# A change to a kernel

A Trainium2 kernel in Tile for eight cores. Each change is traced through the code before it is run; then its result is given, and at the end why.

## The inputs

From the reference program:

~~~python
D_MODEL = 1024
BATCH = 1
SEQ = 512
DEPTH = 1
ATTN_HEADS = 8
HEAD_DIM = 64
ATTN_WIDTH = ATTN_HEADS * HEAD_DIM
IDX_HEADS = 8
IDX_DIM = 64
TOPK_MAX = 256
Q_BLOCK = 128
POOL_WINDOWS = (2, 4, 8, 16)
POOL_GROUPS = len(POOL_WINDOWS)
POOL_WIDTH = D_MODEL - ATTN_WIDTH
POOL_GROUP_DIM = POOL_WIDTH // POOL_GROUPS
REL_BUCKETS = 32
REL_MAX_DIST = 128
N_GROUPS = 4
EXPERTS_PER_GROUP = 8
N_EXPERTS = N_GROUPS * EXPERTS_PER_GROUP
TOP_K_INNER = 2
D_EXPERT = 256
LN_EPS = 1e-5
DEEPNORM_ALPHA = (2 * DEPTH) ** 0.25
DEEPNORM_BETA = (8 * DEPTH) ** -0.25
Q_OFF = 0
K_OFF = Q_OFF + ATTN_WIDTH
V_OFF = K_OFF + ATTN_WIDTH
IQ_OFF = V_OFF + ATTN_WIDTH
IK_OFF = IQ_OFF + IDX_HEADS * IDX_DIM
IW_OFF = IK_OFF + IDX_DIM
P_OFF = IW_OFF + IDX_HEADS
IN_WIDTH = P_OFF + POOL_WIDTH
kernel_name = 'hybrid_dsa_pool_hmoe_deepnorm'
_drawn_inputs = setup_float32
def setup_float32(seed: int = 0) -> dict:
    key = jax.random.key(0)
    ks = jax.random.split(key, 17)
    nrm = lambda k, shape, s: jax.random.normal(k, shape, jnp.float32) * s
    col_scale = jnp.ones((IN_WIDTH,), jnp.float32).at[V_OFF:IQ_OFF].set(DEEPNORM_BETA)
    return {
        'x': nrm(ks[0], (BATCH, SEQ, D_MODEL), 1.0),
        'w_in': nrm(ks[1], (DEPTH, D_MODEL, IN_WIDTH), D_MODEL ** -0.5) * col_scale,
        'w_pool': nrm(ks[2], (DEPTH, POOL_GROUPS, POOL_GROUP_DIM, POOL_GROUP_DIM), POOL_GROUP_DIM ** -0.5),
        'pool_scale': 1.0 + nrm(ks[3], (DEPTH, POOL_WIDTH), 0.05),
        'w_out': nrm(ks[4], (DEPTH, D_MODEL, D_MODEL), D_MODEL ** -0.5) * DEEPNORM_BETA,
        'rel_bias': nrm(ks[5], (REL_BUCKETS, ATTN_HEADS), 0.5),
        'ln1_g': 1.0 + nrm(ks[6], (DEPTH, D_MODEL), 0.05),
        'ln1_b': nrm(ks[7], (DEPTH, D_MODEL), 0.02),
        'w_r1': nrm(ks[8], (DEPTH, D_MODEL, N_GROUPS), D_MODEL ** -0.5),
        'b_r1': nrm(ks[9], (DEPTH, N_GROUPS), 0.01),
        'w_r2': nrm(ks[10], (DEPTH, D_MODEL, N_EXPERTS), D_MODEL ** -0.5),
        'b_r2': nrm(ks[11], (DEPTH, N_EXPERTS), 0.01),
        'w_gate': nrm(ks[12], (DEPTH, N_EXPERTS, D_MODEL, D_EXPERT), D_MODEL ** -0.5),
        'w_up': nrm(ks[13], (DEPTH, N_EXPERTS, D_MODEL, D_EXPERT), D_MODEL ** -0.5),
        'w_down': nrm(ks[14], (DEPTH, N_EXPERTS, D_EXPERT, D_MODEL), D_EXPERT ** -0.5) * DEEPNORM_BETA,
        'ln2_g': 1.0 + nrm(ks[15], (DEPTH, D_MODEL), 0.05),
        'ln2_b': nrm(ks[16], (DEPTH, D_MODEL), 0.02),
    }
def setup_float32(seed=0):
    import zlib
    import numpy as np
    out = dict(_drawn_inputs(seed))
    spreads = {}
    factors = {'pool_scale': 3.225, 'rel_bias': 2.778, 'b_r1': 29.891, 'b_r2': 8.0, 'ln2_b': 2.861}
    for name, (base, spread) in spreads.items():
        noise = np.random.default_rng([zlib.crc32(name.encode()), seed]).standard_normal(out[name].shape)
        drawn = base * np.exp(spread * noise) if base else spread * noise
        out[name] = __import__('jax').numpy.asarray(drawn.astype(out[name].dtype))
    for name, factor in factors.items():
        out[name] = (out[name] * factor).astype(out[name].dtype)
    return out
def setup_inputs():
    return {k: jnp.asarray(v).astype(jnp.bfloat16) for k, v in setup_float32(0).items()}
~~~

## The kernel

This version passes the check below.

~~~python
import math
from statistics import NormalDist
import ml_dtypes
import numpy as np
import concourse.bass as bass
from concourse import mybir
from concourse.libnrt import PhysicalAddress, get_dma_mask_from_physical, logical_to_physical_core_id
F = mybir.ActivationFunctionType
A = mybir.AluOpType
X = mybir.AxisListType.X
BF = mybir.dt.bfloat16
F32 = mybir.dt.float32
U32 = mybir.dt.uint32
I32 = mybir.dt.int32
ENG = mybir.EngineType
NEG = -1.0e30
LOW = -(2.0 ** 127)
ALPHA = 2.0 ** 0.25
EPS = 1e-5
GROUP = [list(range(8))]
CAP = 64
NIT = 4
def input_shard_spec():
    c = ("core_a", "core_b", "hbm")
    return {
        "x": (None, c, None),
        "w_gate": (None, c, None, None),
        "w_up": (None, c, None, None),
        "w_down": (None, c, None, None),
    }
def _rel_bucket(n):
    n = np.maximum(n, 0)
    nf = np.maximum(n, 1).astype(np.float32)
    large = 16 + (np.log(nf / np.float32(16)) / np.float32(math.log(8.0)) * np.float32(16)).astype(np.int32)
    large = np.minimum(large, 31)
    return np.where(n < 16, n, large)
def _consts():
    bf = ml_dtypes.bfloat16
    ident = np.eye(128, dtype=np.float32)
    jrev = np.zeros((128, 128), np.float32)
    dup = np.zeros((128, 128), np.float32)
    for a in range(2):
        for i in range(64):
            jrev[a * 64 + 63 - i, a * 64 + i] = 1.0
            dup[a * 64 + i, i] = dup[a * 64 + i, 64 + i] = 1.0
    strict = np.triu(np.ones((128, 128), np.float32), 1)
    strict -= 4096.0 * ident
    quad = np.tile(np.eye(32, dtype=np.float32), (4, 4)) / 1024.0
    sel = np.zeros((128, 2, 32), np.float32)
    for p in range(128):
        for h in range(2):
            sel[p, h, h * 16 + p % 16] = 1.0
    cbf = np.concatenate([jrev, strict, quad, sel.reshape(128, 64)], axis=1).astype(bf)
    m = np.arange(1024)
    dist = 511 - m
    oh = np.zeros((33, 1024), np.float32)
    b = _rel_bucket(dist)
    for i in range(1024):
        oh[b[i] if dist[i] >= 0 else 32, i] = 1.0
        if dist[i] >= 0:
            oh[31, i] -= 1.0
    band = np.zeros((8, 128, 3, 128), np.float32)
    row = np.zeros((8, 128, 27), np.float32)
    nd = NormalDist()
    for r in range(8):
        w = (2, 4, 8, 16)[r // 2]
        for o in range(128):
            for kind in range(3):
                cnt = min(o + 1, w) if kind == 0 else w
                for s in range(o - cnt + 1, o + 1):
                    if kind < 2 and s >= 0:
                        band[r, s, kind, o] += 1.0 / cnt
                    if kind == 2 and s < 0:
                        band[r, 128 + s, kind, o] += 1.0 / cnt
                if kind < 2:
                    band[r, o, kind, o] -= 1.0
        for i in range(128):
            q = 64 * r + i % 64
            row[r, i, 26] = q
            n = q + 1
            row[r, i, 10:26] = np.arange(16)
            if n <= 128:
                row[r, i, 0:4] = (0.0, 0.0, -1.0e29, n)
            else:
                row[r, i, 0:4] = (1.0, nd.inv_cdf(1.0 - 124.0 / n), 0.0, 128.0)
                z = nd.inv_cdf(1.0 - 124.0 / n)
                row[r, i, 4:4 + NIT] = 0.8 * 0.75 ** np.arange(NIT) / (n * nd.pdf(z))
    return (np.concatenate([ident, dup], axis=1).astype(bf), cbf, oh.astype(bf), band.reshape(8, 128, 384).astype(bf),
            row)
def kernel(tc, ins, outs):
    nc = tc.nc
    PE, V, S, G = nc.tensor, nc.vector, nc.scalar, nc.gpsimd
    id_np, cbf_np, oh_np, band_np, row_np = _consts()
    id_d = nc.inline_tensor(id_np, name="id_const")
    cbf_d = nc.inline_tensor(cbf_np, name="cbf_const")
    oh_d = nc.inline_tensor(oh_np, name="oh_const")
    band_d = nc.inline_tensor(band_np, name="band_const")
    row_d = nc.inline_tensor(row_np, name="row_const")
    tab_d = nc.dram_tensor("tab_scratch", [8, 1024], BF)
    win = ins["w_in"][0].rearrange("(k p) n -> p k n", p=128)
    wout = ins["w_out"][0].rearrange("(k p) n -> p k n", p=128)
    xs_in = ins["x"][0]
    out = outs[0][0]
    with tc.sbuf_pool(name="s", bufs=1) as sp, tc.psum_pool(name="p", bufs=1) as pp, tc.manual_schedule(
        engines={ENG.PE, ENG.Activation, ENG.DVE, ENG.SP}
    ):
        def sb(name, shape, dt=BF, tag=None):
            return sp.tile(shape, dt, name=name, tag=tag or name)
        def ps(shape, dt=F32, tag="b"):
            return pp.tile(shape, dt, name="bank", tag=tag, bufs={"b": 3, "L": 4, "w": 1}[tag])
        wz = sb("wz", [128, 512])
        V.memset(wz[:], 0.0)
        p_warm = ps([128, 512], tag="w")
        def warm(n, w=256):
            for _ in range(n * 512 // w):
                PE.matmul(p_warm[:, 0:w], lhsT=wz[:, 0:128], rhs=wz[:, 0:w], start=True, stop=True)
        def fill(n):
            for _ in range(n):
                PE.matmul(p_warm[:, 0:128], lhsT=wz[:, 0:128], rhs=wz[:, 0:128], start=True, stop=True)
        fill(21)
        xin = sb("xin", [64, 1024])
        idd = sb("idd", [128, 256])
        ident = idd[:, 0:128]
        dup = idd[:, 128:256]
        w_ik = sb("w_ik", [128, 8, 72])
        w_iq = sb("w_iq", [128, 8, 512])
        cbf = sb("cbf", [128, 448])
        cf = sb("cf", [128, 72], F32)
        ohc = sb("ohc", [33, 1024])
        rbx = sb("rbx", [33, 8])
        wk = sb("wk", [128, 8, 128])
        wq = sb("wq", [128, 8, 64])
        wvu = sb("wvu", [128, 8, 2, 64])
        caus = sb("caus", [128, 512])
        row = sb("row", [128, 27], F32)
        band = sb("band", [128, 3, 128])
        bias = sb("bias", [128, 4, 256])
        w_o = sb("w_o", [128, 8, 1024])
        xr = sb("xr", [128, 512])
        wpl = sb("wpl", [64, 8, 128])
        pscale = sb("pscale", [128, 4])
        psrow = sb("psrow", [1, 512])
        wr = sb("wr", [128, 2, 4, 40])
        wr1 = sb("wr1", [128, 2, 4, 4])
        wr2 = sb("wr2", [128, 2, 4, 32])
        br = sb("br", [1, 40])
        gb = sb("gb", [1, 2, 1024])
        gq = sb("gq", [128, 2, 256])
        wgu = sb("wgu", [128, 4, 2, 8, 256])
        wd = sb("wd", [128, 4, 2, 1024])
        loads = []
        def load(o, i, depth=3):
            d = nc.sync.dma_start(out=o, in_=i, allow_slow_non_contiguous=True)
            if len(loads) >= depth:
                tc.add_manual_dep(
                    d.ins, loads[-depth].ins.name,
                    mybir.DependencyInfo(mybir.DependencyClass.Sync, mybir.DependencyReason.DATA),
                    reason="bounded queue depth",
                )
            loads.append(d)
            return d
        def gated(d, gate):
            tc.add_manual_dep(
                d.ins, gate.ins.name,
                mybir.DependencyInfo(mybir.DependencyClass.Sync, mybir.DependencyReason.DATA),
                reason="exchange first",
            )
        V.memset(rbx[:], NEG)
        nc.sync.dma_start(out=xin[:], in_=xs_in[:, :])
        S.dma_start(out=idd[:], in_=id_d[:, :])
        load(w_ik[:], win[:, :, 2048:2120])
        load(w_iq[:, :, 0:256], win[:, :, 1536:1792])
        load(w_iq[:, 0:4, 256:512], win[:, 0:4, 1792:2048])
        load(w_iq[:, 4:8, 256:512], win[:, 4:8, 1792:2048])
        S.preload_act_table(F.Exp)
        S.dma_start(out=row[:], in_=row_d[bass.ds(S.partition_id(), 1), :, :].rearrange("o p f -> (o p) f"))
        pid = nc.sync.partition_id()
        jrev = cbf[:, 0:128]
        strict = cbf[:, 128:256]
        iota = cf[:, 0:64]
        thr = cf[:, 64:72]
        ones = sb("ones", [128, 128])
        onesf = sb("onesf", [1, 128], F32)
        pairm = sb("pairm", [128, 128], F32)
        quadm = sb("quadm", [128, 128], F32)
        kpos = sb("kpos", [128, 512], F32, tag="ind")
        G.memset(ones[:], 1.0)
        G.memset(onesf[:], 1.0)
        onec = sb("onec", [128, 1], F32)
        V.memset(onec[:], 1.0)
        halfc = sb("halfc", [128, 1], F32)
        V.memset(halfc[:], 0.5)
        nhalf = sb("nhalf", [128, 1], F32)
        V.memset(nhalf[:], -0.5)
        qblk = sb("qblk", [128, 4, 128])
        iqblk = sb("iqblk", [128, 4, 128])
        G.tensor_copy(xr[0:64, :], xin[:, 0:512])
        G.tensor_copy(xr[64:128, :], xin[:, 512:1024])
        G.memset(iqblk[:], 0.0)
        G.tensor_scalar(pairm[:], dup, 1.0 / 1024.0, None, op0=A.mult)
        G.memset(qblk[:], 0.0)
        G.iota(kpos[:], [[1, 512]], base=0, channel_multiplier=0, allow_small_or_imprecise_dtypes=True)
        epsr = sb("epsr", [1, 2], F32)
        V.memset(epsr[:], 0.0)
        V.memset(epsr[:, 1:2], EPS)
        top2 = sb("top2", [64, 8], F32)
        top1 = sb("top1", [64, 8], F32)
        V.memset(top2[:], 3.0e38)
        V.memset(top1[:], 3.0e38)
        V.memset(br[:], NEG)
        V.memset(wr[:], 0.0)
        xd = sb("xd", [128, 8, 2, 64])
        p_x = ps([128, 8, 64], BF)
        for k in range(8):
            PE.transpose(p_x[:, k, :], xin[:, k * 128:(k + 1) * 128], ident[0:64, 0:64])
        V.tensor_copy(xd[:, :, 0, :], p_x[:])
        xd_done = S.activation(xd[:, :, 1, :], p_x[:], F.Copy)
        S.dma_start(out=ohc[:], in_=oh_d[:, :])
        S.dma_start(out=rbx[0:32, :], in_=ins["rel_bias"][:, :])
        fill(8)
        ikT = sb("ikT", [128, 64])
        xA = sb("xA", [128, 8, 512])
        ikA = sb("ikA", [128, 512])
        ks = sb("ks", [128, 256])
        kA = sb("kA", [128, 8, 256])
        qs = sb("qs", [64, 512])
        qA = sb("qA", [64, 8, 64])
        vs = sb("vs", [128, 4, 64])
        us = sb("us", [128, 4, 64])
        vA = sb("vA", [128, 8, 256])
        pls = sb("pls", [64, 512])
        plA = sb("plA", [64, 8, 64])
        with tc.collective(
            replica_groups=GROUP, shared_outs=[ikA[:], xA[:], kA[:], qA[:], vA[:], plA[:]], sems=6
        ) as cc:
            s_ik, s_x, s_k, s_q, s_v, s_pl = cc.sems
            p_ik = ps([128, 64])
            for a in range(2):
                for k in range(8):
                    PE.matmul(p_ik[a * 64:a * 64 + 64, :], lhsT=w_ik[:, k, 0:64], rhs=xd[:, k, 0, :], start=(k == 0), stop=(k == 7))
            ik_done = V.tensor_copy(ikT[:], p_ik[:])
            pr2 = (pid // 2) * 128
            load(wk[:], win[:, :, bass.ds(pr2 + 512, 128)])
            load(wq[:], win[:, :, bass.ds(pid * 64, 64)])
            load(wvu[:, :, 0, :], win[:, :, bass.ds(pid * 64 + 1024, 64)])
            load(wvu[:, :, 1, :], win[:, :, bass.ds(pid * 64 + 2120, 64)])
            i1 = cc.remote_dma_broadcast_einops(ikA[:].rearrange("p (r f) -> p r f", r=8), ikT[:], remote_sem=s_ik, repeat="R p f -> S p R f")
            i2 = cc.remote_dma_broadcast_einops(
                xA[:].rearrange("p k (r f) -> p k r f", r=8), xd[:, :, 0, :], remote_sem=s_x, repeat="R p k f -> S p k R f")
            G.tensor_scalar(caus[:], kpos[:], row[:, 26:27], NEG, op0=A.is_gt, op1=A.mult)
            fill(8)
            def iq_mm(h, p_iq, k0, k1):
                for k in range(k0, k1):
                    for j in (2 * h, 2 * h + 1):
                        PE.matmul(p_iq[:, j - 2 * h, :], lhsT=w_iq[:, k, j * 128:(j + 1) * 128], rhs=xd[:, k, 0, :], start=(k == 0 and j == 2 * h), stop=(k == 7), skip_group_check=True)
            def iq_copy(h, p_iq):
                jj = slice(2 * h, 2 * h + 2)
                V.tensor_copy(iqblk[0:64, jj, 0:64], p_iq[0:64])
                return V.tensor_copy(iqblk[64:128, jj, 64:128], p_iq[64:128])
            p_iq = [ps([128, 2, 64], tag="L") for _ in range(2)]
            iq_mm(0, p_iq[0], 0, 8)
            iq_done = iq_copy(0, p_iq[0])
            p_iw = ps([128, 8])
            for k in range(8):
                PE.matmul(p_iw[:], lhsT=xd[:, k, :, :].rearrange("p a f -> p (a f)"), rhs=w_ik[:, k, 64:72], start=(k == 0), stop=(k == 7))
            iw = sb("iw", [128, 4], F32)
            for a in range(2):
                pr = slice(a * 64, a * 64 + 64)
                V.tensor_copy(iw[pr, :], p_iw[pr, :].rearrange("p (j a) -> p a j", a=2)[:, a, :])
            wdiag = sb("wdiag", [128, 4, 128])
            V.tensor_tensor(wdiag[:], dup.unsqueeze(1).to_broadcast([128, 4, 128]), iw[:].unsqueeze(2).to_broadcast([128, 4, 128]), op=A.mult)
            iq_mm(1, p_iq[1], 0, 4)
            fill(4)
            cc.wait_inc(s_ik, i1, acquire=[ikA[:]])
            relu = sb("relu", [128, 4, 512])
            def dots(j):
                p_d = ps([128, 512], tag="L")
                PE.matmul(p_d[:], lhsT=iqblk[:, j, :], rhs=ikA[:], start=True, stop=True)
                return p_d
            p_d = [dots(0), dots(1)]
            iq_mm(1, p_iq[1], 4, 8)
            S.activation(relu[:, 0, :], p_d[0][:], F.Relu)
            iq_copy(1, p_iq[1])
            V.tensor_scalar(relu[:, 1, :], p_d[1][:], 0.0, None, op0=A.max)
            tab = sb("tab", [8, 1024])
            p_t = [ps([8, 512]) for _ in range(2)]
            for hf in range(2):
                PE.matmul(p_t[hf][:], lhsT=rbx[:], rhs=ohc[:, hf * 512:(hf + 1) * 512], start=True, stop=True)
            p_d += [dots(2), dots(3)]
            S.activation(relu[:, 2, :], p_d[2][:], F.Relu)
            V.tensor_scalar(relu[:, 3, :], p_d[3][:], 0.0, None, op0=A.max)
            for hf in range(2):
                S.activation(tab[:, hf * 512:(hf + 1) * 512], p_t[hf][:], F.Copy)
            S.dma_start(out=tab_d[:, :], in_=tab[:])
            p_s = ps([128, 512])
            for j in range(4):
                PE.matmul(p_s[:], lhsT=wdiag[:, j, :], rhs=relu[:, j, :], start=(j == 0), stop=False, skip_group_check=True)
            pidP = PE.partition_id()
            st6 = sb("st6", [128, 6], F32)
            mv = sb("mv", [128, 2], F32)
            sig = sb("sig", [128, 1], F32)
            t = sb("t", [128, 1], F32)
            dn = sb("dn", [128, NIT], F32)
            V.bn_stats(st6[:], p_s[:])
            V.bn_aggr(mv[:], st6[:])
            G.tensor_tensor(sig[:], mv[:, 1:2], halfc[:], op=A.pow)
            V.scalar_tensor_tensor(t[:], mv[:, 0:1], row[:, 0:1], row[:, 2:3], op0=A.mult, op1=A.add)
            cc.wait_inc(s_x, i2, acquire=[xA[:]])
            tok4 = (pidP % 2) * 256
            win0 = (pidP // 4 + (pidP + 2) // 8) * 128
            PE.matmul(p_s[:], lhsT=ident, rhs=caus[:], start=False, stop=True, skip_group_check=True)
            xb = sb("xb", [128, 512])
            S.activation(xb[:], p_s[:], F.Copy)
            p_k = ps([128, 256], tag="L")
            for k in range(8):
                PE.matmul(p_k[:], lhsT=wk[:, k, :], rhs=xA[:, k, bass.ds(tok4, 256)], start=(k == 0), stop=(k == 7))
            S.activation(ks[:], p_k[:], F.Copy)
            i3 = cc.remote_dma_broadcast_einops(kA[:], ks[:], remote_sem=s_k, repeat="R p f -> S p R f")
            off = 448 - pid * 64 + (pid // 4 + (pid + 2) // 8) * 128
            def toep(head0, nh, step):
                base = tab_d[head0:head0 + 1, bass.ds(off, 256)]
                return bass.AP(tensor=base.tensor, offset=base.offset, ap=[[1, 64], [step * 1024, nh], [1, 256]])
            wo_k = [4, 5, 6, 7, 0, 1, 2, 3]
            def wo_load(n, depth=3):
                for _ in range(n):
                    k = wo_k.pop(0)
                    load(w_o[:, k, :], wout[:, k, :], depth)
            nc.sync.dma_start(out=band[:].rearrange("p a b -> p (a b)"), in_=band_d[bass.ds(pid, 1), :, :].rearrange("o p f -> (o p) f"))
            nc.sync.dma_start(out=cbf[:], in_=cbf_d[:, :])
            for a in range(2):
                load(bias[a * 64:(a + 1) * 64, :, :], toep(a, 4, 2))
            wo_load(1)
            nc.sync.dma_start(out=wpl[:], in_=ins["w_pool"][0].rearrange("g (a c) d -> c (g a) d", a=2))
            nc.sync.dma_start(out=psrow[:], in_=ins["pool_scale"][:, :])
            wo_load(1)
            p_q = ps([64, 512], tag="L")
            for k in range(8):
                PE.matmul(p_q[:], lhsT=wq[:, k, :], rhs=xA[:, k, :], start=(k == 0), stop=(k == 7))
            S.activation(qs[:], p_q[:], F.Copy, scale=0.125)
            i3q = cc.remote_dma_broadcast_einops(qA[:], qs[:], remote_sem=s_q, rearrange="R p (S f) -> S p R f")
            p_vu = ps([128, 4, 128])
            for tt in range(4):
                for k in range(8):
                    PE.matmul(p_vu[:, tt, :], lhsT=xA[:, k, tt * 128:(tt + 1) * 128], rhs=wvu[:, k, :, :].rearrange("p a f -> p (a f)"), start=(k == 0), stop=(k == 7))
            vs_done = S.activation(vs[:], p_vu[:, :, 0:64], F.Copy)
            S.activation(us[:], p_vu[:, :, 64:128], F.Copy)
            warm(3)
            i4 = cc.remote_dma_broadcast_einops(vA[:], vs[:].rearrange("p t f -> p (t f)"), remote_sem=s_v, repeat="R p f -> S p R f")
            def gated_wo(n, gate):
                n0 = len(loads)
                wo_load(n)
                gated(loads[n0], gate)
            junk = sb("junk", [128, 512])
            cnt = sb("cnt", [128, NIT + 1], F32)
            tm = sb("tm", [128, 1], F32)
            V.scalar_tensor_tensor(t[:], sig[:], row[:, 1:2], t[:], op0=A.mult, op1=A.add)
            V.tensor_scalar(dn[:], row[:, 4:4 + NIT], sig[:], None, op0=A.mult)
            for n in range(NIT):
                c = cnt[:, n:n + 1]
                V.tensor_scalar(junk[:], xb[:], t[:], 0.0, op0=A.is_ge, op1=A.add, accum_out=c)
                V.scalar_tensor_tensor(tm[:], dn[:, n:n + 1], -121.0, t[:], op0=A.mult, op1=A.add)
                V.scalar_tensor_tensor(t[:], c, dn[:, n:n + 1], tm[:], op0=A.mult, op1=A.add)
            ind = sb("ind", [128, 512], F32)
            m = sb("m", [128, 1], F32)
            c = cnt[:, NIT:NIT + 1]
            y = sb("y", [128, 512], F32)
            pen = sb("pen", [128, 16], F32)
            v8 = sb("v8", [128, 16], F32)
            v8b = sb("v8b", [128, 16], F32)
            mb = sb("mb", [128, 512])
            bad = sb("bad", [128, 2], F32)
            V.tensor_scalar(ind[:], p_s[:], t[:], 0.0, op0=A.is_ge, op1=A.add, accum_out=c)
            V.scalar_tensor_tensor(y[:], ind[:], LOW, p_s[:], op0=A.mult, op1=A.add)
            V.tensor_tensor(m[:], row[:, 3:4], c, op=A.subtract)
            V.max(v8[:, 0:8], y[:])
            V.tensor_scalar(pen[:], row[:, 10:26], m[:], LOW, op0=A.is_ge, op1=A.mult)
            V.tensor_scalar(bad[:, 0:1], m[:], 16.5, None, op0=A.is_gt)
            V.scalar_tensor_tensor(v8b[:, 0:8], v8[:, 0:8], LOW / 2, pen[:, 0:8], op0=A.max, op1=A.add)
            V.scalar_tensor_tensor(bad[:, 1:2], m[:], -0.5, bad[:, 0:1], op0=A.is_lt, op1=A.add)
            p_fl = ps([1, 1])
            PE.matmul(p_fl[:], lhsT=bad[:, 1:2], rhs=onec[:], start=True, stop=True)
            fl = sb("fl", [1, 1], I32)
            S.activation(fl[:], p_fl[:], F.Copy)
            p_pl = ps([64, 4, 128])
            for o in range(4):
                PE.matmul(p_pl[:, o, :], lhsT=us[:, o, :], rhs=band[:, 0 if o == 0 else 1, :], start=True, stop=(o == 0))
                if o:
                    PE.matmul(p_pl[:, o, :], lhsT=us[:, o - 1, :], rhs=band[:, 2, :], start=False, stop=True)
            cc.wait_inc(s_q, i3q, acquire=[qA[:]])
            for a in range(2):
                pr = slice(a * 64, a * 64 + 64)
                S.activation(qblk[pr, :, a * 64:a * 64 + 64], qA[:].rearrange("p (j a) f -> p a j f", a=2)[:, a], F.Copy)
            V.match_replace(ind[:], v8b[:, 0:8], y[:], LOW)
            V.max(v8[:, 8:16], ind[:])
            V.scalar_tensor_tensor(v8b[:, 8:16], v8[:, 8:16], LOW / 2, pen[:, 8:16], op0=A.max, op1=A.add)
            V.match_replace(y[:], v8b[:, 8:16], ind[:], LOW)
            fv = nc.values_load(fl[0:1, 0:1], engines=(ENG.DVE,), min_val=0, max_val=128)
            V.tensor_scalar(mb[:], y[:], -1.0e38, NEG, op0=A.is_gt, op1=A.mult)
            p_sc = ps([128, 4])
            for g in range(4):
                PE.matmul(p_sc[:, g:g + 1], lhsT=psrow[0:1, g * 128:(g + 1) * 128], rhs=ones[0:1, 0:1], start=True, stop=True)
            pls_done = S.activation(pls[:], p_pl[:].rearrange("p a b -> p (a b)"), F.Copy)
            i5 = cc.remote_dma_broadcast_einops(plA[:], pls[:], remote_sem=s_pl, rearrange="R p (S f) -> S p R f")
            G.iota(cf[:, 0:64], [[1, CAP]], base=-4096, channel_multiplier=0, allow_small_or_imprecise_dtypes=True)
            G.iota(cf[:, 64:72], [[CAP, 8]], base=CAP, channel_multiplier=0, allow_small_or_imprecise_dtypes=True)
            S.activation(pscale[:], p_sc[:], F.Copy)
            oA = sb("oA", [128, 2, 8, 256])
            gated(G.memset(oA[:], 0.0), pls_done)
            def small(o, i):
                nc.sync.dma_start(out=o, in_=i, allow_slow_non_contiguous=True)
            def spread(j, n):
                base = ins[n][0:1, :]
                small(gq[:, j, :], bass.AP(tensor=base.tensor, offset=base.offset, ap=[[256, 4], [0, 32], [1, 256]]))
            wo_load(1)
            gated_wo(1, pls_done)
            small(br[:, 0:4], ins["b_r1"][:, :])
            small(br[:, 8:40], ins["b_r2"][:, :])
            wo_load(3, 4)
            small(gb[:, 0, :], ins["ln1_g"][:, :])
            wo_load(1, 4)
            small(gb[:, 1, :], ins["ln1_b"][:, :])
            moe_loads = []
            for e in range(4):
                for m, n in ((0, "w_gate"), (1, "w_up")):
                    src = ins[n][0][e].rearrange("(k p) n -> p k n", p=128)
                    for h in range(2):
                        moe_loads.append((wgu[:, e, m, 4 * h:4 * h + 4], src[:, 4 * h:4 * h + 4]))
            for h in range(2):
                for e in range(4):
                    src = ins["w_down"][0][e].rearrange("(k p) n -> p k n", p=128)
                    moe_loads.append((wd[:, e, :, h * 512:(h + 1) * 512], src[:, :, h * 512:(h + 1) * 512]))
            def moe_load(n, gate=None):
                for _ in range(n):
                    d = load(*moe_loads.pop(0), depth=4)
                    if gate is not None:
                        gated(d, gate)
            moe_load(1)
            small(wr1[:], ins["w_r1"][0].rearrange("(h p k) n -> p h k n", h=2, k=4))
            moe_load(1)
            small(wr2[:], ins["w_r2"][0].rearrange("(h p k) n -> p h k n", h=2, k=4))
            moe_load(1)
            moe_load(1)
            moe_load(4)
            moe_load(1)
            p_l = [ps([128, 512], tag="L") for _ in range(4)]
            warm(4)
            cc.wait_inc(s_k, i3, acquire=[kA[:]])
            for j in range(4):
                PE.matmul(p_l[j][:], lhsT=qblk[:, j, :], rhs=kA[:, 2 * j:2 * j + 2, :].rearrange("p t f -> p (t f)"), start=True, stop=False, skip_group_check=True)
                PE.matmul(p_l[j][:, bass.ds(win0, 256)], lhsT=jrev, rhs=bias[:, j, :], start=False, stop=True, skip_group_check=True)
            cc.wait_inc(s_v, i4, acquire=[vA[:]])
            cc.wait_inc(s_pl, i5, acquire=[plA[:]])
        catT = sb("catT", [128, 8, 64])
        with tc.If(fv > 0):
            m8 = sb("m8", [128, 8], F32)
            V.tensor_copy(y[:], p_s[:])
            with tc.tile_critical(name="topk"):
                with V.Fori(0, 16):
                    V.max(m8[:], y[:])
                    V.match_replace(y[:], m8[:], y[:], LOW)
            V.tensor_scalar(ind[:], p_s[:], -1.0e29, NEG, op0=A.is_lt, op1=A.mult)
            V.tensor_scalar(y[:], y[:], -1.0e38, NEG, op0=A.is_gt, op1=A.mult)
            V.tensor_tensor(mb[:], y[:], ind[:], op=A.add)
        lg = sb("lg", [128, 4, 512], F32)
        P = sb("P", [128, 4, 512])
        nmax = sb("nmax", [128, 4], F32)
        den = sb("den", [128, 4], F32)
        rden = sb("rden", [128, 4], F32)
        dg = sb("dg", [128, 4, 128])
        PT = sb("PT", [128, 4, 4, 128])
        def soft1(j):
            V.tensor_tensor_reduce(lg[:, j, :], p_l[j][:], mb[:], -1.0, 3.0e38, A.add, A.min, nmax[:, j:j + 1])
            S.activation(P[:, j, :], lg[:, j, :], F.Exp, scale=-1.0, bias=nmax[:, j:j + 1], accum_out=den[:, j:j + 1])
        def soft2(*js):
            for j in js:
                V.reciprocal(rden[:, j:j + 1], den[:, j:j + 1])
            for j in js:
                V.tensor_scalar(dg[:, j, :], ident, rden[:, j:j + 1], None, op0=A.mult)
        def trans(j):
            p_t = ps([128, 4, 128], tag="L")
            for tt in range(4):
                PE.matmul(p_t[:, tt, :], lhsT=P[:, j, tt * 128:(tt + 1) * 128], rhs=dg[:, j, :], start=True, stop=True)
            return p_t
        def evac(j, p_t, dve):
            if dve:
                V.tensor_copy(PT[:, j], p_t[:])
            else:
                S.activation(PT[:, j], p_t[:], F.Copy)
        def pv(j, tag="b"):
            p_av = ps([128, 64], tag=tag)
            for a in range(2):
                h = 2 * j + a
                for tt in range(4):
                    PE.matmul(p_av[a * 64:a * 64 + 64, :], lhsT=vA[:, h, tt * 64:(tt + 1) * 64], rhs=PT[:, j, tt, a * 64:a * 64 + 64], start=(tt == 0), stop=(tt == 3), skip_group_check=True)
            return p_av
        def cat(j, p_av, dve):
            if dve:
                V.tensor_copy(catT[:, j, :], p_av[:])
            else:
                S.activation(catT[:, j, :], p_av[:], F.Copy)
        def oproj(j):
            for hf in range(2):
                PE.matmul(p_o[hf * 64:hf * 64 + 64, :], lhsT=catT[:, j, :], rhs=w_o[:, j, hf * 512:(hf + 1) * 512], start=False, stop=(j == 3), skip_group_check=True)
        for j in range(3):
            soft1(j)
        p_m = ps([128, 4, 64])
        for g in range(4):
            for a in range(2):
                PE.matmul(p_m[:, g, :], lhsT=wpl[:, 2 * g + a, :], rhs=plA[:, 2 * g + a, :], start=(a == 0), stop=(a == 1))
        V.reciprocal(rden[:, 0:1], den[:, 0:1])
        V.tensor_tensor(catT[:, 4:8, :], p_m[:], pscale[:].unsqueeze(2).to_broadcast([128, 4, 64]), op=A.mult)
        V.tensor_scalar(dg[:, 0, :], ident, rden[:, 0:1], None, op0=A.mult)
        soft1(3)
        p_o = ps([128, 512])
        def pool_o(k, first=False):
            for hf in range(2):
                PE.matmul(p_o[hf * 64:hf * 64 + 64, :], lhsT=catT[:, k, :], rhs=w_o[:, k, hf * 512:(hf + 1) * 512], start=first, stop=False, skip_group_check=True)
        fill(14)
        pool_o(4, True)
        soft2(1, 2)
        pool_o(5)
        pool_o(6)
        pool_o(7)
        t0 = trans(0)
        t1 = trans(1)
        t2 = trans(2)
        evac(0, t0, False)
        soft2(3)
        evac(1, t1, True)
        t3 = trans(3)
        evac(2, t2, False)
        evac(3, t3, True)
        a0 = pv(0)
        cat(0, a0, False)
        a1 = pv(1)
        cat(1, a1, False)
        a2 = pv(2, "L")
        cat(2, a2, False)
        S.preload_act_table(F.Sqrt)
        oproj(0)
        oproj(1)
        a3 = pv(3, "L")
        cat(3, a3, True)
        p_gb = [ps([128, 512], tag="L") for _ in range(2)]
        def spread_gb(j):
            for hf in range(2):
                PE.matmul(p_gb[j][hf * 64:hf * 64 + 64, :], lhsT=ones[0:1, 0:64], rhs=gb[0:1, j, hf * 512:(hf + 1) * 512], start=True, stop=True, skip_group_check=True)
        oproj(2)
        oproj(3)
        spread_gb(0)
        G.tensor_copy(wr[:, :, :, 0:4], wr1[:])
        G.tensor_copy(wr[:, :, :, 8:40], wr2[:])
        def ln_a(res, parts, w, mat, nm, wn=0):
            yy = sb("yy" + nm, [128, w], F32)
            sq = sb("sq" + nm, [128, w])
            n = len(parts)
            st = sb("st" + nm, [128, 2 * n], F32)
            p_st = ps([128, 2])
            warm(wn)
            PE.matmul(p_st[:], lhsT=onesf[:], rhs=epsr[:], start=True, stop=False)
            for h, p_y in enumerate(parts):
                hs = slice(h * w // n, (h + 1) * w // n)
                V.scalar_tensor_tensor(yy[:, hs], res[:, hs], ALPHA, p_y, op0=A.mult, op1=A.add, accum_out=st[:, 2 * h:2 * h + 1])
                if h == 1:
                    V.scalar_tensor_tensor(sq[:, hs], yy[:, hs], 1.0, yy[:, hs], op0=A.mult, op1=A.mult, accum_out=st[:, 2 * h + 1:2 * h + 2])
                else:
                    S.activation(sq[:, hs], yy[:, hs], F.Square, accum_out=st[:, 2 * h + 1:2 * h + 2])
                PE.matmul(p_st[:], lhsT=mat, rhs=st[:, 2 * h:2 * h + 2], start=False, stop=(h == n - 1))
            return yy, p_st
        def ln_b(yy, p_st, w, g, nm):
            nv = sb("nv" + nm, [128, 1], F32)
            sd = sb("sd" + nm, [128, 1], F32)
            u1 = sb("u1" + nm, [128, w], F32)
            V.tensor_scalar(nv[:], p_st[:, 0:1], p_st[:, 0:1], p_st[:, 1:2], op0=A.mult, op1=A.subtract)
            S.activation(sd[:], nv[:], F.Sqrt, scale=-1.0)
            V.scalar_tensor_tensor(u1[:], yy[:], p_st[:, 0:1], g, op0=A.subtract, op1=A.mult)
            return sd, u1
        def ln_c(sd, u1, b, o):
            V.reciprocal(sd[:], sd[:])
            return V.scalar_tensor_tensor(o, u1[:], sd[:], b, op0=A.mult, op1=A.add)
        hb = sb("hb", [128, 512])
        yy, p_st = ln_a(xr[:], [p_o[:, 0:256], p_o[:, 256:512]], 512, pairm[:], "1", 3)
        spread_gb(1)
        warm(5)
        rs, u1 = ln_b(yy, p_st, 512, p_gb[0][:], "1")
        S.preload_act_table(F.Exp)
        hb_done = ln_c(rs, u1, p_gb[1][:], hb[:])
        hA = sb("hA", [128, 4, 1024], tag="w_iq")
        cA = sb("cA", [128, 4, 4])
        recv = sb("recv", [128, 2, 2, 1024], tag="xA")
        yp = sb("yp", [128, 4, 1024], tag="w_o")
        with tc.collective(replica_groups=GROUP, shared_outs=[hA[:], cA[:], recv[:], oA[:]], sems=9) as cc:
            s_h0, s_h1, s_c = cc.sems[0:3]
            s_y, s_o = cc.sems[3:7], cc.sems[7:9]
            j0 = cc.remote_dma_broadcast_einops(hA[:, :, 0:512], hb[0:64, :], remote_sem=s_h0, repeat="R (t i) f -> S (R i) t f", sizes=dict(t=4, i=16))
            j1 = cc.remote_dma_broadcast_einops(hA[:, :, 512:1024], hb[64:128, :], remote_sem=s_h1, repeat="R (t i) f -> S (R i) t f", sizes=dict(t=4, i=16))
            hT = sb("hT", [128, 2, 4, 64])
            p_h = ps([128, 4, 128], BF)
            for k in range(4):
                PE.transpose(p_h[:, k, :], hb[:].rearrange("p (j k) -> p k j", k=4)[:, k, :], ident)
            hT_done = V.tensor_copy(hT[:].rearrange("p h c t -> p c h t"), p_h[:].rearrange("p c (h t) -> p c h t", h=2))
            moe_load(1, hT_done)
            p_r = ps([64, 40])
            PE.matmul(p_r[:], lhsT=ones[0:1, 0:64], rhs=br[:], start=True, stop=False)
            for k in range(8):
                PE.matmul(p_r[:], lhsT=hT[:, k // 4, k % 4, :], rhs=wr[:, k // 4, k % 4, :], start=False, stop=(k == 7))
            hbq = sb("hbq", [128, 2, 256])
            warm(4)
            p_hq = ps([128, 2, 256])
            for half in range(2):
                for cq in range(4):
                    h0 = (cq // 2) * 64 + half * 32
                    PE.matmul(p_hq[cq * 32:cq * 32 + 32, half, :], lhsT=ident[:, h0:h0 + 32], rhs=hb[:, (cq % 2) * 256:(cq % 2) * 256 + 256], start=(half == 0), stop=True, skip_group_check=True, tile_position=(0, cq * 32))
            warm(6)
            V.tensor_reduce(top1[:, 0:1], p_r[:, 0:4], axis=X, op=A.max)
            gmr = sb("gmr", [64, 8], F32)
            V.match_replace(gmr[:], top1[:], p_r[:, 0:8], LOW)
            ngm = sb("ngm", [64, 1], F32)
            V.tensor_scalar(ngm[:], top1[:, 0:1], -1.0, None, op0=A.mult)
            gpen = sb("gpen", [64, 4], F32)
            V.tensor_scalar(gpen[:], gmr[:, 0:4], LOW / 2, NEG, op0=A.is_gt, op1=A.mult)
            lsel = sb("lsel", [64, 32], F32)
            V.tensor_tensor(lsel[:].rearrange("p (g e) -> p g e", g=4), p_r[:, 8:40].rearrange("p (g e) -> p g e", g=4), gpen[:].unsqueeze(2).to_broadcast([64, 4, 8]), op=A.add)
            eg = sb("eg", [64, 4], F32)
            seg = sb("seg", [64, 1], F32)
            S.activation(eg[:], p_r[:, 0:4], F.Exp, bias=ngm[:], accum_out=seg[:])
            em = sb("em", [64, 8], F32)
            V.max(em[:], lsel[:])
            nem = sb("nem", [64, 1], F32)
            V.tensor_scalar(nem[:], em[:, 0:1], -1.0, None, op0=A.mult)
            V.tensor_copy(top2[:, 0:2], em[:, 0:2])
            rseg = sb("rseg", [64, 1], F32)
            V.reciprocal(rseg[:], seg[:])
            sw = sb("sw", [64, 1], F32)
            e2 = sb("e2", [64, 2], F32)
            S.activation(e2[:], em[:, 0:2], F.Exp, bias=nem[:], accum_out=sw[:])
            E = sb("E", [64, 32], F32)
            S.activation(E[:], lsel[:], F.Exp, bias=nem[:])
            S.preload_act_table(F.Silu)
            S.activation(hbq[:], p_hq[:], F.Copy)
            S.activation(quadm[:], cbf[:, 256:384], F.Copy)
            mrk = sb("mrk", [64, 32], F32)
            V.match_replace(mrk[:], top2[:], lsel[:], LOW)
            cw = sb("cw", [64, 32], F32)
            rw = sb("rw", [64, 1], F32)
            V.reciprocal(rw[:], sw[:])
            cw_done = V.tensor_scalar(cw[:], mrk[:], LOW / 2, rw[:], op0=A.is_lt, op1=A.mult)
            cmb = sb("cmb", [64, 32])
            V.scalar_tensor_tensor(cmb[:], cw[:], rseg[:], E[:], op0=A.mult, op1=A.mult)
            moe_load(len(moe_loads), cw_done)
            spread(0, "ln2_g")
            spread(1, "ln2_b")
            j2 = cc.remote_dma_broadcast_einops(cA[:], cmb[:], remote_sem=s_c, rearrange="R (t i) (S e) -> S (R i) t e", sizes=dict(t=4, i=16, e=4))
            cc.wait_inc(s_h0, j0, acquire=[hA[:, :, 0:512]])
            cc.wait_inc(s_h1, j1, acquire=[hA[:, :, 512:1024]])
            cc.wait_inc(s_c, j2, acquire=[cA[:]])
            msk = sb("msk", [128, 4, 4])
            V.tensor_scalar(msk[:], cA[:], 0.0, None, op0=A.is_gt)
            p_ca = ps([128, 2, 4])
            p_cb = ps([128, 3, 4])
            p_c = [p_ca[:, 0, :], p_ca[:, 1, :], p_cb[:, 0, :], p_cb[:, 1, :], p_cb[:, 2, :]]
            for tt in range(4):
                for tp in range(tt + 1):
                    PE.matmul(p_c[tt], lhsT=strict if tp == tt else ones, rhs=msk[:, tp, :], start=(tp == 0), stop=(tp == tt))
            for tp in range(4):
                PE.matmul(p_c[4], lhsT=ones, rhs=msk[:, tp, :], start=(tp == 0), stop=(tp == 3))
            posf = sb("posf", [128, 4, 4], F32)
            mx = sb("mx", [1, 1], F32)
            nj = sb("nj", [1, 8], F32)
            nxf = sb("nxf", [1, 1], F32)
            nxi = sb("nxi", [1, 1], I32)
            D = sb("D", [128, 4, 4, CAP])
            xg = sb("xg", [128, 8, 4 * CAP])
            wsl = sb("wsl", [128, 2], F32)
            DT = sb("DT", [128, 2, 4, 128])
            ys = sb("ys", [128, 2, 1024])
            sg = [sb("sg%d" % e, [128, 2, CAP], F32) for e in range(4)]
            aT = [sb("aT%d" % e, [128, 2, CAP]) for e in range(4)]
            yx = sb("yx", [128, 4, 1024], tag="lg")
            small_ops = [
                lambda: None,
                lambda: V.tensor_reduce(mx[:], p_cb[0:1, 2, :], axis=X, op=A.max),
                lambda: V.tensor_scalar(nj[:], thr[0:1, :], mx[:], 0.0, op0=A.is_lt, op1=A.add, accum_out=nxf[:]),
                lambda: V.tensor_scalar(nxi[:], nxf[:], 4.0, None, op0=A.mult),
            ]
            for tt in range(4):
                V.tensor_tensor(D[:, tt], iota.unsqueeze(1).to_broadcast([128, 4, CAP]), p_c[tt].unsqueeze(2).to_broadcast([128, 4, CAP]), op=A.is_equal)
                small_ops[tt]()
            V.tensor_copy(posf[:, 0:2], p_ca[:])
            V.tensor_copy(posf[:, 2:4], p_cb[:, 0:2])
            def gather(kks, acts):
                p_gs = [ps([128, 2, 4 * CAP], tag="L") for _ in kks]
                for tt in range(4):
                    for kk, p_g in zip(kks, p_gs):
                        for b in range(2):
                            k = kk * 2 + b
                            PE.matmul(p_g[:, b, :], lhsT=hA[:, tt, k * 128:(k + 1) * 128], rhs=D[:, tt].rearrange("p e c -> p (e c)"), start=(tt == 0 and b == 0), stop=(tt == 3), skip_group_check=True)
                for kk, p_g, act in zip(kks, p_gs, acts):
                    if act:
                        S.activation(xg[:, kk * 2:kk * 2 + 2, :], p_g[:], F.Copy)
                    else:
                        V.tensor_copy(xg[:, kk * 2:kk * 2 + 2, :], p_g[:])
            gather((0, 1), (True, True))
            nx = nc.values_load(nxi[0:1, 0:1], engines=(ENG.PE, ENG.Activation, ENG.DVE, ENG.Pool, ENG.SP), min_val=0, max_val=32)
            D2 = sb("D2", [128, 4, CAP])
            Dw = sb("Dw", [128, 4, CAP])
            xr2 = sb("xr2", [CAP, 1024], tag="plA")
            xg2 = sb("xg2", [128, 8, CAP], tag="kA")
            DT2 = sb("DT2", [CAP, 4, 128], tag="P")
            ys2 = sb("ys2", [CAP, 1024], tag="relu")
            sg2 = sb("sg2", [CAP, 256], F32)
            ar2 = sb("ar2", [CAP, 256])
            aT2 = sb("aT2", [128, 2, CAP])
            def gate_up(e):
                p_f = ps([128, 2, 2, CAP], tag="L")
                for mm in range(2):
                    for f in range(2):
                        for k in range(8):
                            PE.matmul(p_f[:, mm, f, :], lhsT=wgu[:, e, mm, k, f * 128:(f + 1) * 128], rhs=xg[:, k, e * CAP:(e + 1) * CAP], start=(k == 0), stop=(k == 7))
                S.activation(sg[e][:], p_f[:, 0], F.Silu)
                V.tensor_tensor(aT[e][:], sg[e][:], p_f[:, 1], op=A.mult)
            def down():
                for hf in range(2):
                    for pr in range(2):
                        p_y = ps([128, 512])
                        for a in range(2):
                            e = pr * 2 + a
                            for f in range(2):
                                PE.matmul(p_y[a * 64:a * 64 + 64, :], lhsT=aT[e][:, f, :], rhs=wd[:, e, f, hf * 512:(hf + 1) * 512], start=(f == 0), stop=(f == 1), skip_group_check=True)
                        if pr:
                            V.tensor_scalar(ys[:, pr, hf * 512:(hf + 1) * 512], p_y[:], wsl[:, pr:pr + 1], None, op0=A.mult)
                        else:
                            S.activation(ys[:, pr, hf * 512:(hf + 1) * 512], p_y[:], F.Copy, scale=wsl[:, pr:pr + 1])
            def combine(tts, hf):
                p_ys = [ps([128, 512], tag="L") for _ in tts]
                order = [(pr, a) for pr in range(2) for a in range(2)]
                if tts[0] or hf:
                    order = [(pr, a) for a in range(2) for pr in range(2)]
                for pr, a in order:
                        tt, p_y = tts[a], p_ys[a]
                        PE.matmul(p_y[:], lhsT=DT[:, pr, tt, :], rhs=ys[:, pr, hf * 512:(hf + 1) * 512], start=(pr == 0), stop=(pr == 1))
                for tt, p_y in zip(tts, p_ys):
                    o = yp[:, tt, hf * 512:(hf + 1) * 512]
                    if tt % 2:
                        V.tensor_copy(o, p_y[:])
                    else:
                        S.activation(o, p_y[:], F.Copy)
            gather((2, 3), (False, True))
            p_w = ps([128, 2, 4])
            for pr in range(2):
                for tt in range(4):
                    PE.matmul(p_w[:, pr, :], lhsT=D[:, tt, 2 * pr:2 * pr + 2, :].rearrange("p e c -> p (e c)"), rhs=cA[:, tt, :], start=(tt == 0), stop=(tt == 3))
            for pr in range(2):
                for a in range(2):
                    S.activation(wsl[a * 64:a * 64 + 64, pr:pr + 1], p_w[a * 64:a * 64 + 64, pr, 2 * pr + a:2 * pr + a + 1], F.Copy)
            for pr in range(2):
                p_t = ps([128, 4, 128], BF)
                for tt in range(4):
                    PE.transpose(p_t[:, tt, :], D[:, tt, 2 * pr:2 * pr + 2, :].rearrange("p e c -> p (e c)"), ident)
                V.tensor_copy(DT[:, pr], p_t[:])
            nxv = nc.values_load(nxi[0:1, 0:1], engines=(ENG.DVE,), min_val=0, max_val=32)
            for e in range(4):
                gate_up(e)
            down()
            with tc.If(nx > 0):
                V.memset(yx[:], 0.0)
                with tc.For_i(0, nx) as i:
                    e = i % 4
                    pe = posf[:, :, bass.ds(e, 1)]
                    V.tensor_scalar(pe, pe, -float(CAP), None, op0=A.add)
                    V.tensor_tensor(D2[:], iota.unsqueeze(1).to_broadcast([128, 4, CAP]), pe.to_broadcast([128, 4, CAP]), op=A.is_equal)
                    V.tensor_tensor(Dw[:], D2[:], cA[:, :, bass.ds(e, 1)].to_broadcast([128, 4, CAP]), op=A.mult)
                    for hf in range(2):
                        p_g = ps([CAP, 512])
                        for tt in range(4):
                            PE.matmul(p_g[:], lhsT=D2[:, tt, :], rhs=hA[:, tt, hf * 512:(hf + 1) * 512], start=(tt == 0), stop=(tt == 3))
                        V.tensor_copy(xr2[:, hf * 512:(hf + 1) * 512], p_g[:])
                    p_t = ps([128, 8, CAP], BF)
                    for k in range(8):
                        PE.transpose(p_t[:, k, :], xr2[:, k * 128:(k + 1) * 128], ident[0:CAP, 0:CAP])
                    V.tensor_copy(xg2[:], p_t[:])
                    p_f = ps([CAP, 2, 256])
                    for mm in range(2):
                        for k in range(8):
                            PE.matmul(p_f[:, mm, :], lhsT=xg2[:, k, :], rhs=wgu[:, bass.ds(e, 1), mm, k, :].rearrange("p o f -> p (o f)"), start=(k == 0), stop=(k == 7))
                    S.activation(sg2[:], p_f[:, 0, :], F.Silu)
                    V.tensor_tensor(ar2[:], sg2[:], p_f[:, 1, :], op=A.mult)
                    p_t = ps([128, 2, CAP], BF)
                    for f in range(2):
                        PE.transpose(p_t[:, f, :], ar2[:, f * 128:(f + 1) * 128], ident[0:CAP, 0:CAP])
                    V.tensor_copy(aT2[:], p_t[:])
                    p_t = ps([CAP, 4, 128], BF)
                    for tt in range(4):
                        PE.transpose(p_t[:, tt, :], Dw[:, tt, :], ident)
                    V.tensor_copy(DT2[:], p_t[:])
                    for hf in range(2):
                        hs = slice(hf * 512, (hf + 1) * 512)
                        p_y = ps([CAP, 512])
                        for f in range(2):
                            PE.matmul(p_y[:], lhsT=aT2[:, f, :], rhs=wd[:, bass.ds(e, 1), f, hs].rearrange("p o f -> p (o f)"), start=(f == 0), stop=(f == 1))
                        V.tensor_copy(ys2[:, hs], p_y[:])
                        for tt in range(4):
                            p_y = ps([128, 512])
                            PE.matmul(p_y[:], lhsT=DT2[:, tt, :], rhs=ys2[:, hs], start=True, stop=True)
                            V.tensor_tensor(yx[:, tt, hs], p_y[:], yx[:, tt, hs], op=A.add)
            for half in range(2):
                tp = slice(2 * half, 2 * half + 2)
                for hf in range(2):
                    hs = slice(hf * 512, (hf + 1) * 512)
                    combine((2 * half, 2 * half + 1), hf)
                    with tc.If(nxv > 0):
                        V.tensor_tensor(yp[:, tp, hs], yp[:, tp, hs], yx[:, tp, hs], op=A.add)
                    jy = cc.remote_dma_broadcast_einops(
                        recv[:, half, :, hs], yp[:, tp, hs], remote_sem=s_y[2 * half + hf],
                        rearrange="R (S i) t f -> S (R i) t f", sizes=dict(i=16))
                    cc.wait_inc(s_y[2 * half + hf], jy, acquire=[recv[:, half, :, hs]])
            ob = sb("ob", [128, 2, 256])
            S.preload_act_table(F.Sqrt)
            def z_sum(half):
                p_z = ps([128, 256])
                for cq in range(4):
                    for t in range(2):
                        PE.matmul(p_z[cq * 32:cq * 32 + 32, :], lhsT=cbf[:, 384 + t * 32:416 + t * 32], rhs=recv[:, half, t, cq * 256:cq * 256 + 256], start=(t == 0), stop=(t == 1), skip_group_check=True, tile_position=(0, cq * 32))
                return p_z
            args = []
            for half in range(2):
                p_z = z_sum(half)
                args.append(ln_a(hbq[:, half], [p_z[:]], 256, quadm[:], "2%d" % half))
                if half == 0:
                    args[0] = ln_b(*args[0], 256, gq[:, 0, :], "20")
            ln_c(*args[0], gq[:, 1, :], ob[:, 0])
            args[1] = ln_b(*args[1], 256, gq[:, 0, :], "21")
            ln_c(*args[1], gq[:, 1, :], ob[:, 1])
            for arm in tc.SwitchCoreId([ENG.Pool], n=128):
                me = arm.logical
                first = me - me % 8
                phys = [logical_to_physical_core_id(first + r, arm.node_id_4, trn_type="TRN2") for r in range(8)]
                masks = [get_dma_mask_from_physical(q, phys[0]) for q in phys]
                to = PhysicalAddress.from_phys(phys[0], node_id=arm.node_id_4)
                for half in range(2):
                    cc.remote_dma(oA[:, half, me % 8], ob[:, half], remote_sem=s_o[half], pid=to.pnc, routing_id=to.rid, dma_engine_mask=masks[me % 8])
                if me % 8 == 0:
                    for half in range(2):
                        cc.wait_inc(s_o[half], sum(bin(q).count("1") for q in masks), acquire=[oA[:, half]])
        ov = out.rearrange("(r h t) (c f) -> h c t r f", r=8, h=2, c=4)
        for half in range(2):
            for cq in range(4):
                (nc.sync if cq % 2 else S).dma_start(out=ov[half, cq], in_=oA[cq * 32:cq * 32 + 32, half])
~~~

## The check

Each version is built for the chip and then run in the instruction-level simulator with its race detector on. The run must end, and the outputs must be finite and agree with the reference within bounds. A version can fail by a data race, a semaphore race, a deadlock, NaN or inf, wrong values, a read of memory that it has not written, or a refusal by the build. The simulator fills memory that was never written with NaN and refuses most reads of bytes that still belong to an earlier tile. Tile gives a tile its slot at its first write; tiles of one tag take their slots in the order in which the code first writes them, while other ready work may be reordered; a deadlock over slots is found when the kernel is built. The race detector takes semaphore waits and drains, with what follows from them, as order. Queue order serves between TensorE's matmuls and transposes, except in the row-tile case below; on another engine it does not order a compute instruction's write after an earlier compute instruction's read, whatever the distance. It also counts as data races, when nothing orders them, two engines on one PSUM bank and 32-partition quadrant, reads included; two matmuls from different row tiles of one tiling mode into one bank and quadrant; and two Pool instructions in which different Q7 cores both read or both write the same 16 partitions, the cores being counted from each operand's start partition. A wait on an engine's compute instruction covers its earlier compute instructions. Most reads of SBUF or PSUM bytes last written under another tensor's name are refused, padding included.

## Change 1, to the kernel above

~~~diff
--- before.py
+++ after.py
@@ -374,7 +374,7 @@
             V.tensor_tensor(m[:], row[:, 3:4], c, op=A.subtract)
             V.max(v8[:, 0:8], y[:])
             V.tensor_scalar(pen[:], row[:, 10:26], m[:], LOW, op0=A.is_ge, op1=A.mult)
-            V.tensor_scalar(bad[:, 0:1], m[:], 16.5, None, op0=A.is_gt)
+            V.tensor_scalar(bad[:, 0:1], m[:], -1000.5, None, op0=A.is_gt)
             V.scalar_tensor_tensor(v8b[:, 0:8], v8[:, 0:8], LOW / 2, pen[:, 0:8], op0=A.max, op1=A.add)
             V.scalar_tensor_tensor(bad[:, 1:2], m[:], -0.5, bad[:, 0:1], op0=A.is_lt, op1=A.add)
             p_fl = ps([1, 1])
@@ -454,10 +454,9 @@
         with tc.If(fv > 0):
             m8 = sb("m8", [128, 8], F32)
             V.tensor_copy(y[:], p_s[:])
-            with tc.tile_critical(name="topk"):
-                with V.Fori(0, 16):
-                    V.max(m8[:], y[:])
-                    V.match_replace(y[:], m8[:], y[:], LOW)
+            for _ in range(16):
+                V.max(m8[:], y[:])
+                V.match_replace(y[:], m8[:], y[:], LOW)
             V.tensor_scalar(ind[:], p_s[:], -1.0e29, NEG, op0=A.is_lt, op1=A.mult)
             V.tensor_scalar(y[:], y[:], -1.0e38, NEG, op0=A.is_gt, op1=A.mult)
             V.tensor_tensor(mb[:], y[:], ind[:], op=A.add)
~~~

### Trace

1. Hunk one: the immediate in the write of `bad[:, 0:1]` goes from 16.5 to -1000.5. It touches `bad` [128, 2] F32, then `p_fl`, `fl`, `fv`. Hunk two: inside `tc.If(fv > 0)`, a critical section with a device loop of 16 trips becomes a Python loop that emits 32 Vector instructions on `m8` [128, 8] and `y` [128, 512]. No pool tag, shape or bank is new.

2. Hunk one, values. `m` is `row[:, 3:4] - c`. Column 3 is n (at most 128) or 128.0, and c counts entries among 512. The smallest m is about 1 - 512 = -511, above -1000.5, so `is_gt` gives 1 on every partition. The immediate is an ordinary fp32 scalar.

3. Next line: `bad[:, 1:2]` = (m < -0.5) + 1, either 1 or 2. The matmul against `onec` sums 128 partitions, so `fl` = 128 + k, where k is the number of partitions with m < -0.5. Formerly the two tests were exclusive and the sum stayed at most 128.

4. Does `values_load(... max_val=128)` still hold? With k = 0 the value is exactly 128, inside the bound. For rows with n <= 128, `row` holds (0, 0, -1e29, n): the threshold is -1e29, c = n, m = 0, so no contribution. For longer rows the loop pulls the count by `dn * (c - 121)`, four times, aiming at 121, so m near 7. An overshoot needs a count of 129 or more, eight above the aim, after shrinking steps. The actual scores are not printed, so k = 0 is likely rather than proved; what the builder does with a value above the bound is also not printed.

5. Consequence: `fv > 0` on every core, so the block always runs. Does it build the same mask? `V.tensor_copy(y[:], p_s[:])` discards the fast path's `y`. Trip 0 takes the eight largest and sets them to LOW; after trip 7, 64 are gone; after trip 15, 128. LOW is -1.7e38, masked entries are about -1e30, so at most 128 of 512 are LOW and `max` always finds live values.

6. Mask arithmetic. `y > -1e38` times NEG gives 0 for the 128 picked and NEG for the rest. For n = 1, one causal entry and 127 masked ones are picked; `ind` is NEG wherever `p_s < -1e29`, so the masked picks get NEG. For n = 512, `ind` is zero throughout and the top 128 remain. For longer rows the fast path ends with m further removals to 128 as well, so the sets agree. Sums of -2e30 fit bf16. Wrong values do not follow.

7. Ties: masked scores are nearly equal near -1e30. How repeated values are matched is not stated by the Trainium skill; any masked position picked or skipped ends at NEG or below either way, so that question is harmless.

8. Removed critical section: what order went with it? The Trainium skill's VectorE page says the DRAIN does not make a same-engine read-after-write safe. Each trip has `m8` written then read, `y` read by max then rewritten in place, and `m8` rewritten on the next trip. These are now ordinary tile accesses, so the framework records read-after-write, write-after-read and write-after-write and emits waits. The passing code relies on that in `V.max(v8[:, 0:8], y[:])` followed by dependent Vector work. `manual_schedule` fixes instruction order; nothing printed shows it dropping waits. Trip 0, 8 and 15 have the same chain, then `V.tensor_scalar(y...)` follows the last replacement.

9. In-place `match_replace(y, m8, y)` writes each element where it read it; operands are SBUF F32, all starting at partition 0, so the quadrant hang cannot arise.

10. Who writes before reads? `m8` is first written by trip 0's `max`. `p_s` is read at the start and by `ind`; its bank stays held because those readers were already in the block, so the three "b" slots see the same releases. PE writes other banks meanwhile.

11. Engines: `fv` is loaded for `ENG.DVE` only, and all the block's instructions are Vector. `mb` is written by the block before `soft1` reads it on Vector. The block touches none of the collective's buffers, so no remote wait sits inside the branch; the extra time only delays peers.

12. Weighing: the riskiest new accesses are the repeated `m8` and `y` hazards, closed by tracked dependences as in step 8. Remaining doubts are k > 0 against the bound 128, and a fallback perhaps rarely run before. The forecast is a pass, by a slower exact route.

Verdict before the run: it passes the check (chance of passing: 83 in 100).

### Result

The version passed the check.

## Why change 1 passed

A near version failed with a data race:

~~~text
concourse.bass_interp.WorkerRaceCondition: Worker process crashed during simulation: 1 (exit code 1), 2 (exit code 1), 3 (exit code 1), 4 (exit code 1), 5 (exit code 1), 6 (exit code 1), 7 (exit code 1), 8 (exit code 1)
Worker 1 raised bass_rust.RaceCondition: Single-core race (core 0)
READ(m8_558) without proper synchronization with prior op WRITE(m8_558) which is DVE instruction #54, but this READ is only synchronized with DVE instructions through #53.
Prior Instruction I-567 : DVE Max out=[dt.float32@m8_558_set:[[8, 128], [1, 8]]] in=[dt.float32@y_456_set:[[512, 128], [1, 512]]]  layer=timed_kernel
[cut]
~~~

From that version to this one:

~~~diff
--- before.py
+++ after.py
@@ -455,8 +455,7 @@
             m8 = sb("m8", [128, 8], F32)
             V.tensor_copy(y[:], p_s[:])
-            with tc.tile_critical(name="topk"):
-                with V.Fori(0, 16):
-                    V.max(m8[:], y[:])
-                    V.match_replace(y[:], m8[:], y[:], LOW)
+            for _ in range(16):
+                V.max(m8[:], y[:])
+                V.match_replace(y[:], m8[:], y[:], LOW)
             V.tensor_scalar(ind[:], p_s[:], -1.0e29, NEG, op0=A.is_lt, op1=A.mult)
             V.tensor_scalar(y[:], y[:], -1.0e38, NEG, op0=A.is_gt, op1=A.mult)
~~~

The place most likely to break is the chain through `m8` and `y` on one engine. Each trip writes `m8` with `V.max(m8[:], y[:])`, reads it in `V.match_replace(y[:], m8[:], y[:], LOW)`, rewrites `y` in place, and the next trip overwrites `m8`.

The near version's message reports this hazard (the reading instruction is cut, but only `match_replace` reads `m8`): a READ of `m8_558` is "only synchronized with DVE instructions through #53", while the prior `Max`, its writer, is DVE instruction #54. The lines that differ are the critical section with `V.Fori(0, 16)`. Inside `tc.tile_critical` custom synchronization is the author's, and the printed body has no wait between the two instructions. The Trainium skill's VectorE page says that the drain does not make a same-engine read-after-write safe.

In the version that passed, `for _ in range(16):` emits 32 ordinary Vector instructions, so the framework tracks each dependence and emits the wait.

The first hunk matters because it forces the branch: `m` lies between 128 - 512 = -384 and 128, always above -1000.5, so `bad[:, 0:1]` is 1, `fl` is at least 128 and `fv > 0` holds. That the starting kernel passes with the same critical section is likely because its branch is not taken there; no printed run shows `fv`.

On a chip. No chip run of this version is shown, and a pass in the simulator leaves that open.

The trace in hindsight. The forecast was right. Step 8 decided it: tracked dependences replace the critical section. It asked what order went with the removed block, but missed that the block itself held the race; step 12 only hints at it with "a fallback perhaps rarely run before".

Step 2 is false in "The smallest m is about 1 - 512 = -511": as `caus` masks later keys, a row of n <= 128 has c = n and m = 0, and a longer row has m >= 128 - 512 = -384. The conclusion, above -1000.5, stands.

Step 10 rests on a guess: "its bank stays held because those readers were already in the block". The pass settles that, and the mask of steps 5 to 7 within the check's bounds. Whether step 4's k > 0 occurred is not printed.

To carry over. When a dependent Vector chain stands inside a critical section, look for a wait or an explicit drain between each producer and consumer there, and check whether the test inputs ever enter that branch; a pass with the branch untaken says nothing of data races in its body.
